# A change to a kernel

A Trainium2 kernel in Tile for eight cores. Each change is traced through the code before it is run; then its result is given, and at the end why.

## The inputs

From the reference program:

~~~python
D_MODEL = 1024
BATCH = 1
SEQ = 1024
DEPTH = 1
HEAD_DIM = 64
A_GROUPS = 12
A_WIDTH = A_GROUPS * HEAD_DIM
A_CHUNK = 128
B_BLOCKS = 12
B_WIDTH = 768
B_BLOCK_DIM = B_WIDTH // B_BLOCKS
B_CONV = 4
RG_C = 8.0
C_HEADS = 12
C_WIDTH = C_HEADS * HEAD_DIM
C_CONFIGS = ((128, 1), (512, 4), (2048, 16))
ATT_BLOCK = 128
N_BUCKETS = 32
MAX_DISTANCE = 2048
N_BRANCH = 3
D_FF = 2816
FFN_CONV = 3
EPS = 1e-6
NEG_INF = -1e30
IN_COLS = 2 * A_WIDTH + 2 * B_WIDTH + 3 * C_WIDTH + N_BRANCH * D_MODEL
kernel_name = "hybrid_gated_parallel_mixers"
_first_inputs = setup_float32
~~~

The reference program's inputs, by name, type and shape, before any split over the cores:

~~~text
x: bfloat16 [1, 1024, 1024]
c: bfloat16 [1, 1024]
w_ada: bfloat16 [1, 1024, 6144]
b_ada: bfloat16 [1, 6144]
norm1: bfloat16 [1, 1024]
w_in: bfloat16 [1, 1024, 8448]
a_ln: bfloat16 [1, 768]
a_ws: bfloat16 [1, 12, 128, 128]
a_bs: bfloat16 [1, 12, 128]
b_conv_w: bfloat16 [1, 4, 768]
b_conv_b: bfloat16 [1, 768]
b_wa: bfloat16 [1, 12, 64, 64]
b_ba: bfloat16 [1, 768]
b_wx: bfloat16 [1, 12, 64, 64]
b_bx: bfloat16 [1, 768]
b_lam: bfloat16 [1, 768]
rel_table: bfloat16 [32, 12]
p_a: bfloat16 [1, 768, 1024]
p_b: bfloat16 [1, 768, 1024]
p_c: bfloat16 [1, 768, 1024]
w_out: bfloat16 [1, 1024, 1024]
norm2: bfloat16 [1, 1024]
f_wgate: bfloat16 [1, 1024, 2816]
f_wup: bfloat16 [1, 1024, 2816]
f_conv_w: bfloat16 [1, 3, 2816]
f_conv_b: bfloat16 [1, 2816]
f_wdown: bfloat16 [1, 2816, 1024]
final_norm: bfloat16 [1024]
~~~

## The kernel

This version passes the check below. Parts that the changes do not touch are left out, as marked.

~~~python
import math
import numpy as np
import ml_dtypes
import concourse.bass as bass
from concourse import mybir
BF = mybir.dt.bfloat16
F32 = mybir.dt.float32
AF = mybir.ActivationFunctionType
OP = mybir.AluOpType
C8 = ("core_a", "core_b", "hbm")
GROUPS = [list(range(8))]
EPS = 1e-6
U_LEN = 1152
def input_shard_spec():
    return {
        "x": (None, C8, None),
        "f_wgate": (None, None, C8),
        "f_wup": (None, None, C8),
        "f_conv_w": (None, None, C8),
        "f_conv_b": (None, C8),
    }
def _bucket(dist):
    max_exact = 16
    d = np.maximum(dist, 1).astype(np.float32)
    large = max_exact + (np.log(d / max_exact) / np.log(2048 / max_exact) * 16).astype(np.int32)
    large = np.minimum(large, 31)
    return np.where(dist < max_exact, dist, large).astype(np.int32)
def _consts():
    bf = ml_dtypes.bfloat16
    y = np.arange(U_LEN)
# ... lines 31 to 42 left out
    ident = np.eye(128, dtype=np.float32)
    tri = np.triu(np.ones((128, 128), np.float32))
    ind = np.zeros((128, 768), np.float32)
    for g in range(12):
        ind[g, g * 64:(g + 1) * 64] = 1.0
    ones = np.ones((128, 128), np.float32)
    main = np.concatenate([ident, tri, ones, ident[::-1]], axis=1).astype(bf)
    side = np.concatenate([oh, ind], axis=1)[:36].astype(bf)
    return main, side
def kernel(tc, ins, outs):
    nc = tc.nc
    main_c, side_c = _consts()
    main_d = nc.inline_tensor(main_c, name="main_tab")
    side_d = nc.inline_tensor(side_c, name="side_tab")
    u_d = nc.dram_tensor("u_scratch", [2, U_LEN], F32)
    g2_d = nc.dram_tensor("g2_scratch", [1024], F32)
    x = ins["x"]
    out = outs[0]
    w_in = ins["w_in"][0].rearrange("(k p) n -> p k n", p=128)
    w_ada = ins["w_ada"][0].rearrange("(p j) n -> p j n", j=8)
    g = nc.gpsimd
    sy = nc.sync
    def after(dma, on):
        tc.add_manual_dep(dma.ins, on.ins.name, mybir.DependencyInfo(mybir.DependencyClass.Sync, mybir.DependencyReason.DATA), reason="hold back")
        return dma
    def bcast(dst, src, name, **pat):
        with tc.collective(replica_groups=GROUPS, shared_outs=[dst], sems=1, stream=name) as cc:
            (recv,) = cc.sems
            n = cc.remote_dma_broadcast_einops(dst, src, remote_sem=recv, **pat)
            cc.wait_inc(recv, n, acquire=[dst])
            return cc.last_trigger
    def a2a(dst, src, name):
        pat = "R p S f -> S p R f" if len(dst.shape) == 3 else "R p S b f -> S p R b f"
        return bcast(dst, src, name, rearrange=pat)
    def ag(dst, src, name):
        pat = "R p f -> S p R f" if len(dst.shape) == 3 else "R p b f -> S p R b f"
        return bcast(dst, src, name, repeat=pat)
    with tc.sbuf_pool(name="pers", bufs=1) as pers, \
# ... lines 81 to 84 left out
        def mm_tile(shape=(128, 512), dt=F32):
            return psm.tile(list(shape), dt, name="mm", tag="mm")
        def big_tile(shape, dt=F32):
            return pss.tile(list(shape), dt, name="sps", tag="s")
        tcount = [0]
        def t_tile(shape, dt=F32, i=None):
            if i is None:
                tcount[0] += 1
                i = tcount[0] % 2
            return pst.tile(list(shape), dt, name="tps", tag=f"t{i}")
        xo = pers.tile([128, 1024], BF, name="xo")
        sy.dma_start(xo[:], x[0, :, :])
        con = pers.tile([128, 512], BF, name="con")
        sy.dma_start(con[:], main_d[:, :])
        cT = pers.tile([128, 8], BF, name="cT")
        nc.scalar.dma_start(cT[:], ins["c"][:, :].rearrange("o (p j) -> p (o j)", j=8))
        ident, tri, ones, flip = (con[:, i * 128:(i + 1) * 128] for i in range(4))
        vra = pers.tile([32, 128], BF, name="vra")
        vr = pers.tile([32, 128], BF, name="vr")
        nc.vector.memset(vra[:], 0.0)
        nc.vector.memset(vr[:], 0.0)
        nc.scalar.dma_start(vra[0:8, :], ins["norm1"][0].rearrange("(k p) -> k p", p=128))
        pidS = nc.sync.partition_id()
        hpS = pidS % 6
        bs = pers.tile([12, 128], BF, name="bs")
        vr2 = pers.tile([4, 384], BF, name="vr2")
        nc.vector.memset(vr2[:], 0.0)
        ind = pers.tile([12, 768], BF, name="ind")
        g.dma_start(vr2[0:3, 0:352], ins["f_conv_w"][0])
        g.dma_start(vr2[3:4, 0:352], ins["f_conv_b"][:, :])
        g.dma_start(vr[8:16, :], ins["norm2"][0].rearrange("(k p) -> k p", p=128))
        mhalf = pers.tile([128, 8], F32, name="mhalf")
        nc.vector.memset(mhalf[:], -0.5)
        epsc = pers.tile([128, 1], F32, name="epsc")
        nc.vector.memset(epsc[:], EPS)
        vca = pers.tile([128, 32], F32, name="vca")
        vc = pers.tile([128, 32], F32, name="vc")
        vf = pers.tile([128, 3, 4], F32, name="vf")
        adaL = pers.tile([128, 6], F32, name="adaL")
        ada1 = pers.tile([128, 8, 2], F32, name="ada1")
        ada2 = pers.tile([128, 8, 4], F32, name="ada2")
        adaf = ada2[:].rearrange("p r i -> p (r i)")
        G1, SH2, SC2, G2 = (adaf[:, 8 * i:8 * i + 8] for i in range(4))
        SH1, SC1 = (ada1[:].rearrange("p r i -> p (r i)")[:, 8 * i:8 * i + 8] for i in range(2))
        s1 = pers.tile([128, 8], F32, name="s1")
        s2 = pers.tile([128, 8], F32, name="s2")
        g1h = pers.tile([128, 8], F32, name="g1h")
        sp4 = pers.tile([128, 2], F32, name="sp4")
        hb = pers.tile([128, 2], F32, name="hb")
        xTo = pers.tile([128, 8, 128], F32, name="xTo")
        identf = pers.tile([128, 128], F32, name="identf")
        wsT = pers.tile([128, 12, 128], BF, name="wsT")
        BB = pers.tile([128, 2, 1024], F32, name="BB", tag="BB")
        relx = pers.tile([36, 2], BF, name="relx")
        wab = pers.tile([128, 2, 128], BF, name="wab")
        aln = pers.tile([128, 768], BF, name="aln")
        fnb = pers.tile([128, 1024], BF, name="fnb")
        qz = pers.tile([128, 2, 1024], BF, name="qz", tag="QZ")
        wp = pers.tile([128, 3, 6, 1024], BF, name="wp", tag="A")
        wo = pers.tile([128, 8, 1024], BF, name="wo", tag="WO")
        wg = pers.tile([128, 8, 352], BF, name="wg")
        wu = pers.tile([128, 8, 352], BF, name="wu")
        bdst = pers.tile([128, 8, 128], BF, name="bdst")
        cdst = pers.tile([128, 8, 128], BF, name="cdst")
        tr = pers.tile([128, 2, 1024], F32, name="tr", tag="TM")
        vln = pers.tile([128, 768], BF, name="vln")
        oa = pers.tile([128, 768], BF, name="oa")
        oT = pers.tile([128, 2, 6, 128], BF, name="oT")
        st6 = pers.tile([128, 2, 6], F32, name="st6")
        mv = pers.tile([128, 2], F32, name="mv")
        ra = pers.tile([128, 1], F32, name="ra")
        x0 = pers.tile([128, 1], F32, name="x0")
# ... lines 157 to 160 left out
        with tc.sbuf_pool(name="ph1", bufs=1) as ph1:
            xnT = ph1.tile([128, 8, 1024], BF, name="xnT")
            wB = [ph1.tile([128, 8, 128], BF, name=f"wB{j}", tag=f"wB{j}") for j in range(4)]
            wT = ph1.tile([128, 8, 320], BF, name="wT")
            wG = ph1.tile([128, 8, 384], BF, name="wG")
            wsn = ph1.tile([128, 12, 128], BF, name="wsn")
            cond = ph1.tile([128, 8], BF, name="cond")
            with tc.sbuf_pool(name="ph0", bufs=1) as ph0:
                wada = ph0.tile([128, 8, 256], BF, name="wada")
                sy.dma_start(wada[:], w_ada[:, :, bass.ds(pidS * 256, 256)])
                xA = [ph0.tile([128, 8, 4, 128], BF, name=f"xA{i}") for i in range(2)]
                def load_b(j):
                    return sy.dma_start(wB[j][:], w_in[:, :, bass.ds(hpS * 128 + 1536 + 768 * j, 128)])
                sy.dma_start(vra[8:10, :], ins["b_ada"][:, bass.ds(pidS * 256, 256)].rearrange("o (s c) -> (o s) c", c=128))
# ... lines 175 to 185 left out
                junk = ph0.tile([128, 1024], BF, name="junk")
                ssq = ph0.tile([128, 4], F32, name="ssq")
# ... lines 188 to 192 left out
                th = ph0.tile([128, 8], F32, name="th")
                nc.vector.tensor_scalar(th[:], cT[:], -80.0, None, op0=OP.max)
                nc.scalar.activation(th[:], th[:], AF.Exp, scale=-1.0)
                xs = ph0.tile([128, 1024], BF, name="xs")
# ... lines 197 to 200 left out
                xT = ph0.tile([128, 8, 128], BF, name="xT")
# ... lines 202 to 228 left out
                side = pers.tile([36, U_LEN], BF, name="side", tag="AD")
# ... lines 230 to 235 left out
                after(sy.dma_start(wT[:, :, 192:320], w_in[:, :, bass.ds(hpS * 128 + 4608, 128)]), last)
                def wpart(b, hf):
                    nm = ("p_a", "p_b", "p_c")[b]
                    return lambda: sy.dma_start(wp[:, b, 3 * hf:3 * hf + 3], ins[nm][0].rearrange("(k p) n -> p k n", p=128)[:, 3 * hf:3 * hf + 3])
                def wopart(hf):
                    return lambda: sy.dma_start(wo[:, 4 * hf:4 * hf + 4], ins["w_out"][0].rearrange("(k p) n -> p k n", p=128)[:, 4 * hf:4 * hf + 4])
                wada2 = []
                def load_ada2():
                    for j in range(4):
                        wada2.append(ph1.tile([128, 2, 512], BF, name=f"wadb{j}", tag=f"wB{j}"))
                        d = sy.dma_start(wada2[j][:], w_ada[:, 2 * j:2 * j + 2, bass.ds(pidS * 512 + 2048, 512)])
                    return d
                after(sy.dma_start(wG[:], w_in[:, :, bass.ds(pidS * 384 + 5376, 384)]), last)
                after(sy.dma_start(wsn[:], ins["a_ws"][0].rearrange("g t s -> t g s")), last)
                after(sy.dma_start(bs[:], ins["a_bs"][0]), last)
                after(sy.dma_start(ind[:], side_d[0:12, U_LEN:]), last)
                loads = [
                    lambda: sy.dma_start(aln[:], ins["a_ln"][0:1, :].broadcast_to([128, 768])),
                ] + [wpart(0, 0), wpart(0, 1), load_ada2] + [wpart(b, hf) for b in (1, 2) for hf in range(2)] + [wopart(0), wopart(1)] + [
                    lambda: sy.dma_start(wg[:], ins["f_wgate"][0].rearrange("(k p) n -> p k n", p=128)),
                    lambda: sy.dma_start(wu[:], ins["f_wup"][0].rearrange("(k p) n -> p k n", p=128)),
                    lambda: sy.dma_start(fnb[:], ins["final_norm"][:].unsqueeze(0).broadcast_to([128, 1024])),
                ]
                def more(inst, n=1):
                    for _ in range(n):
                        if loads:
                            after(loads.pop(0)(), inst)
                def modulate(k):
                    src = xA[k // 4][:, :, k % 4, :]
                    dst = xnT[:, k, :].rearrange("p (r t) -> p r t", t=128)
                    if k % 4 == 2:
                        nc.scalar.activation(dst, src, AF.Identity, bias=SH1[:, k:k + 1], scale=s1[:, k:k + 1])
                    else:
                        nc.vector.tensor_scalar(dst, src, s1[:, k:k + 1], SH1[:, k:k + 1], op0=OP.mult, op1=OP.add)
                us = pers.tile([2, U_LEN], F32, name="us", tag="GD")
                mx = ph1
                def proj(w, n):
                    ps = mm_tile()
                    for k in range(8):
                        nc.tensor.matmul(ps[:], lhsT=w[:, k, :], rhs=xnT[:, k, n * 512:(n + 1) * 512], start=k == 0, stop=k == 7)
                    return ps
                xp = mx.tile([128, 3 + 1024], BF, name="xp")
                nc.vector.memset(xp[:, 0:3], 0.0)
                bps = [mm_tile() for n in range(2)]
                for hf in range(2):
                    for k in range(4 * hf, 4 * hf + 4):
                        modulate(k)
                    for n in range(2):
                        for k in range(4 * hf, 4 * hf + 4):
                            nc.tensor.matmul(bps[n][:], lhsT=wB[0][:, k, :], rhs=xnT[:, k, n * 512:(n + 1) * 512], start=k == 0, stop=k == 7)
                vps = t_tile((128, 32), BF)
                nc.tensor.transpose(vps[:], vr[:], ident[0:32, 0:32])
                nc.vector.tensor_copy(vc[:], vps[:])
                ps = t_tile((128, 12), BF)
                for t in range(3):
                    nc.tensor.transpose(ps[:, 4 * t:4 * t + 4], vr2[:, t * 128:(t + 1) * 128], ident[0:4, 0:4])
                nc.vector.tensor_copy(vf[:].rearrange("p t j -> p (t j)"), ps[:])
                nc.vector.tensor_copy(identf[:], ident)
                for n in range(2):
                    nc.scalar.activation(xp[:, 3 + n * 512:3 + (n + 1) * 512], bps[n][:], AF.Copy)
                lm = ph0.tile([128, 4], F32, name="lm")
                nc.vector.tensor_scalar(lm[:, 0:1], vc[:, 29:30], -1.0, 0.0, op0=OP.mult, op1=OP.max)
                nc.vector.scalar_tensor_tensor(lm[:, 1:2], lm[:, 0:1], 2.0, vc[:, 29:30], op0=OP.mult, op1=OP.add)
                nc.scalar.activation(lm[:, 2:3], lm[:, 1:2], AF.Exp, scale=-1.0)
                nc.scalar.activation(lm[:, 3:4], lm[:, 2:3], AF.Ln, bias=1.0)
                nc.vector.tensor_tensor(lm[:, 0:1], lm[:, 0:1], lm[:, 3:4], op=OP.add)
                nc.vector.tensor_scalar(sp4[:, 0:1], lm[:, 0:1], 4.0, None, op0=OP.mult)
                nc.vector.tensor_scalar(sp4[:, 1:2], lm[:, 0:1], -4.0, None, op0=OP.mult)
                nc.vector.tensor_scalar(hb[:], vc[:, 27:29], 0.5, None, op0=OP.mult)
                nc.scalar.preload_act_table_set("exp_and_others")
            with tc.sbuf_pool(name="mix", bufs=1, reuse_waits="tile") as mx:
                xb = mx.tile([128, 1024], BF, name="xb")
                c1 = mx.tile([128, 1024], F32, name="c1")
                av = mx.tile([128, 1024], F32, name="av")
                c2, xi = tr[:, 0, :], tr[:, 1, :]
                kT = mx.tile([128, 1024], BF, name="kT")
                gb = mx.tile([128, 1024], BF, name="gb")
                asrc = mx.tile([128, 8, 192], BF, name="asrc")
                vv = mx.tile([128, 8, 2, 65], BF, name="vv")
                bsrc = mx.tile([128, 8, 128], BF, name="bsrc")
                csrc = mx.tile([128, 8, 128], BF, name="csrc")
                gsrc = mx.tile([128, 8, 3, 128], BF, name="gsrc")
# ... lines 318 to 352 left out
                for h in range(2):
                    g.dma_start(BB[:, h, :], bass.AP(u_d, h * U_LEN, [[1, 128], [1, 1024]]))
                def gate(b, n, chunk):
                    ps = mm_tile()
                    for k in range(8):
                        nc.tensor.matmul(ps[:], lhsT=wG[:, k, b * 128:(b + 1) * 128], rhs=xnT[:, k, n * 512:(n + 1) * 512], start=k == 0, stop=k == 7)
                        if chunk and k % 2 == 1 and k < 7:
                            yield .53
                    more(nc.scalar.activation(gsrc[:, 4 * n:4 * n + 4, b, :], ps[:].rearrange("p (s t) -> p s t", t=128), AF.Tanh, scale=0.5))
                    yield .53
                nc.scalar.activation(c1[:], c1[:], AF.Sqrt)
                nc.scalar.preload_act_table_set("gelu_apprx_tanh_and_others")
                adst = pers.tile([128, 8, 192], BF, name="adst", tag="AD")
                gdst = pers.tile([128, 8, 3, 128], BF, name="gdst", tag="GD")
# ... lines 367 to 378 left out
                SP_, PB, PT, ST, OPS = {}, {}, {}, {}, {}
                at = tc.sbuf_pool(name="att", bufs=2)
                with at as at:
                    def S(qb):
                        w = (qb + 1) * 128
                        for h in range(2):
                            sps = SP_[h] = big_tile((128, 1024))
                            for n in range(0, w, 512):
                                e = min(n + 512, w)
                                nc.tensor.matmul(sps[:, n:e], lhsT=qz[:, h, qb * 128:(qb + 1) * 128], rhs=kT[:, n:e], start=True, stop=True)
                    SBT = {}
                    def TT(qb, h):
                        w = (qb + 1) * 128
                        if h == 0:
                            ST[qb] = at.tile([128, 4], F32, name="st")
                        sb = SBT[h] = at.tile([128, 1024], F32, name="sb")
                        nc.vector.tensor_tensor_reduce(sb[:, 0:w], SP_[h][:, 0:w], BB[:, h, 896 - qb * 128:1024], 1.0, 3e38, OP.add, OP.min, ST[qb][:, h:h + 1])
                    def E(qb, h):
                        w = (qb + 1) * 128
                        pb = PB[h] = at.tile([128, 1024], BF, name=f"pb{h}", bufs=1)
                        return nc.scalar.activation(pb[:, 0:w], SBT[h][:, 0:w], AF.Exp, bias=ST[qb][:, h:h + 1], scale=-1.0)
                    def T(qb, h):
                        w = (qb + 1) * 128
                        tps = t_tile((128, 1024), BF, h)
                        for kb in range(qb + 1):
                            nc.tensor.transpose(tps[:, kb * 128:(kb + 1) * 128], PB[h][:, kb * 128:(kb + 1) * 128], ident)
                        pt = PT[h] = at.tile([128, 1024], BF, name=f"pt{h}", bufs=1)
                        if h == 0:
                            nc.scalar.activation(pt[:, 0:w], tps[:, 0:w], AF.Copy)
                        else:
                            nc.vector.tensor_copy(pt[:, 0:w], tps[:, 0:w])
                    def PV(qb):
                        ops = t_tile((128, 2, 65), F32, 0)
                        for h in range(2):
                            for kb in range(qb + 1):
                                nc.tensor.matmul(ops[:, h, :], lhsT=PT[h][:, kb * 128:(kb + 1) * 128], rhs=vv[:, kb, h, :], start=kb == 0, stop=kb == qb)
                        nc.vector.reciprocal(ST[qb][:, 2:4], ops[:, :, 64])
                        nc.vector.tensor_tensor(csrc[:, qb, :].rearrange("p (h e) -> p h e", h=2), ops[:, :, 0:64],
                                                ST[qb][:, 2:4].unsqueeze(2).broadcast_to([128, 2, 64]), op=OP.mult)
                    tm2 = []
                    def filler():
# ... lines 420 to 432 left out
                        for q in range(2):
# ... lines 434 to 436 left out
                            nc.vector.tensor_tensor(wsT[:, q * 6:q * 6 + 6, :], ps[:].rearrange("p (g t) -> p g t", t=128),
                                                    tri.unsqueeze(1).broadcast_to([128, 6, 128]), op=OP.mult)
                            yield .4
                        aps2 = mm_tile((128, 8))
                        for s in range(4):
                            for j in range(8):
                                nc.tensor.matmul(aps2[:, s:s + 1], lhsT=wada2[j // 2][:, j % 2, s * 128:(s + 1) * 128], rhs=cond[:, j:j + 1], start=j == 0, stop=j == 7)
                        nc.vector.tensor_tensor(adaL[:, 2:6], aps2[:, 0:4], vc[:, 18:22], op=OP.add)
                        ag(ada2[:], adaL[:, 2:6], "ada2")
                        g.dma_start(g2_d[:].rearrange("(k p) -> p k", p=128), G2)
                        yield .8
                        for i in range(2):
                            ps = mm_tile((128, 384))
                            nc.tensor.matmul(ps[:], lhsT=bs[:], rhs=ind[:, i * 384:(i + 1) * 384], start=True, stop=False)
                            for gg in range(6):
                                gi = i * 6 + gg
                                nc.tensor.matmul(ps[:, gg * 64:(gg + 1) * 64], lhsT=wsT[:, gi, :], rhs=vln[:, gi * 64:(gi + 1) * 64], start=False, stop=gg == 5)
                            nc.vector.tensor_tensor(oa[:, i * 384:(i + 1) * 384].rearrange("p (r c) -> p r c", c=96), ps[:].rearrange("p (r c) -> p r c", c=96), adst[:, 4 * i:4 * i + 4, 0:96], op=OP.mult)
                            yield .5
                        to_channels(0, lambda j: oa[:, j * 128:(j + 1) * 128], ident)
                        yield .5
                        mgt = pers.tile([128, 2, 8, 128], F32, name="mgt", tag="TM")
                        tm2.append(mgt)
                        for b in range(2):
                            src = oT[:, 0] if b == 0 else bdst[:]
                            for c in range(4):
# ... lines 463 to 470 left out
                                yield .8
                    def to_channels(i, src, perm):
                        ps = mm_tile((128, 768), BF)
                        for j in range(6):
                            nc.tensor.transpose(ps[:, j * 128:(j + 1) * 128], src(j), perm)
                        nc.vector.tensor_copy(oT[:, i].rearrange("p k t -> p (k t)"), ps[:])
                        return oT[:, i]
                    fl = filler()
                    def fill(us):
                        while us > 0:
                            c = next(fl, None)
                            if c is None:
                                return
                            us -= c
                    order = [7, 6, 5, 4, 0, 3, 1, 2]
                    for t in range(8):
# ... lines 487 to 491 left out
                        for k in range(8):
                            nc.tensor.matmul(ps[:], lhsT=xnT[:, k, t * 128:(t + 1) * 128], rhs=wT[:, k, :], start=k == 0, stop=k == 7)
                        i_ = nc.scalar.activation(asrc[:, t, :], ps[:, 0:192], AF.Gelu_apprx_tanh)
                        nc.scalar.activation(vv[:, t, :, 0:64], ps[:, 192:320].rearrange("p (h e) -> p h e", h=2), AF.Copy)
                        if t in (0, 3, 6):
                            more(i_)
                    nc.scalar.preload_act_table_set("exp_and_others")
                    a2a(adst[:], asrc[:], "A")
                    fill(1.0)
                    E(7, 0)
                    E(7, 1)
                    quota = [2.4, 2.2, 2.2, 2.0, 2.0, 2.0, 2.0, 2.0]
                    for i, qb in enumerate(order):
                        nx = order[i + 1] if i < 7 else None
                        if nx is not None:
                            S(nx)
                            TT(nx, 0)
                            TT(nx, 1)
                        fill(quota[i] * .5)
                        T(qb, 0)
                        T(qb, 1)
                        if nx is not None:
                            E(nx, 0)
                        fill(quota[i] * .25)
                        if nx is not None:
                            E(nx, 1)
                        fill(quota[i] * .25)
                        PV(qb)
                    a2a(cdst[:], csrc[:], "C")
                    fill(99)
                    mgt = tm2[0]
                    while loads:
                        more(last)
        with tc.sbuf_pool(name="ph2", bufs=1, reuse_waits="tile") as p2:
            mg = mgt[:, 0]
            tm = mgt[:, 1]
            mgb = p2.tile([128, 8, 128], BF, name="mgb")
            nc.vector.tensor_scalar(g1h[:], G1, 0.5, None, op0=OP.mult)
            nc.vector.scalar_tensor_tensor(s2[:], SC2, 1.0, vc[:, 8:16], op0=OP.add, op1=OP.mult)
            src = to_channels(1, lambda j: cdst[:, j, :], flip)
            def ctile(c):
                return (mm_tile if c % 2 == 0 else t_tile)((128, 2, 128))
            for c in range(4):
                ps = ctile(c)
                sl = slice(2 * c, 2 * c + 2)
                for m in range(2):
                    for k in range(6):
                        nc.tensor.matmul(ps[:, m, :], lhsT=wp[:, 2, k, (2 * c + m) * 128:(2 * c + m + 1) * 128], rhs=src[:, k, :], start=k == 0, stop=k == 5)
                nc.vector.scalar_tensor_tensor(tm[:, sl, :], gflat[:, 16 + 2 * c:18 + 2 * c, :], 1.0, ps[:], op0=OP.add, op1=OP.mult)
                nc.vector.tensor_tensor(mgb[:, sl, :], mg[:, sl, :], tm[:, sl, :], op=OP.add)
            x1s = pers.tile([128, 2, 1024], F32, name="x1s", tag="BB")
            x1T = x1s[:, 0].rearrange("p (k t) -> p k t", t=128)
            sq = p2.tile([128, 8, 128], BF, name="sq")
            warm = p2.tile([128, 2], F32, name="warm")
            nc.scalar.activation(warm[:, 0:1], g1h[:, 0:1], AF.Abs)
            nc.scalar.activation(warm[:, 1:2], warm[:, 0:1], AF.Sqrt)
            for c in range(4):
                ps = ctile(c)
                for m in range(2):
                    mm = 2 * c + m
                    for k in range(8):
                        nc.tensor.matmul(ps[:, m, :], lhsT=wo[:, k, mm * 128:(mm + 1) * 128], rhs=mgb[:, k, :], start=k == 0, stop=k == 7)
                for m in range(2):
                    mm = 2 * c + m
                    nc.vector.scalar_tensor_tensor(x1T[:, mm, :], ps[:, m, :], g1h[:, mm:mm + 1], xTo[:, mm, :], op0=OP.mult, op1=OP.add)
                nc.scalar.activation(sq[:, 2 * c:2 * c + 2, :], x1T[:, 2 * c:2 * c + 2, :], AF.Square)
            ps = mm_tile((128, 128))
            for k in range(8):
                nc.tensor.matmul(ps[:], lhsT=ones, rhs=sq[:, k, :], start=k == 0, stop=k == 7)
            r2 = p2.tile([128, 128], F32, name="r2")
            nc.scalar.activation(r2[:], ps[:], AF.Sqrt, bias=epsc[:], scale=1.0 / 1024)
            nc.vector.reciprocal(r2[:], r2[:])
            nc.scalar.activation(warm[:, 0:1], warm[:, 1:2], AF.Gelu_apprx_tanh)
            xn2s = p2.tile([128, 8, 128], BF, name="xn2s")
            xn2 = [pers.tile([128, 8, 4, 128], BF, name="xn2a", tag="WO"), p2.tile([128, 8, 4, 128], BF, name="xn2b")]
            g2b = pers.tile([128, 1024], F32, name="g2b", tag="QZ")
            g.dma_start(g2b[:], g2_d[:].unsqueeze(0).broadcast_to([128, 1024]))
            x1 = x1s[:, 1]
            for hf in range(2):
                ps = t_tile((128, 512))
                for m in range(4):
                    nc.tensor.transpose(ps[:, m * 128:(m + 1) * 128], x1T[:, hf * 4 + m, :], identf[:])
                nc.scalar.activation(x1[:, hf * 512:(hf + 1) * 512], ps[:], AF.Copy)
            for hf in range(2):
                sl = slice(4 * hf, 4 * hf + 4)
                nc.vector.tensor_tensor(tm[:, sl, :], x1T[:, sl, :], r2[:].unsqueeze(1).broadcast_to([128, 4, 128]), op=OP.mult)
                for k in range(4 * hf, 4 * hf + 4):
                    if k % 2 == 0:
                        nc.scalar.activation(xn2s[:, k, :], tm[:, k, :], AF.Identity, bias=SH2[:, k:k + 1], scale=s2[:, k:k + 1])
                    else:
                        nc.vector.tensor_scalar(xn2s[:, k, :], tm[:, k, :], s2[:, k:k + 1], SH2[:, k:k + 1], op0=OP.mult, op1=OP.add)
                trx = ag(xn2[hf][:], xn2s[:, sl, :], f"Y{hf}")
            wd = p2.tile([128, 3, 8, 1024], BF, name="wd")
            wdr = ins["f_wdown"][0].rearrange("(r c) n -> c r n", r=8)
            for t, pw in enumerate((128, 128, 96)):
                for q in range(2):
                    after(sy.dma_start(wd[0:pw, t, 4 * q:4 * q + 4], wdr[t * 128:t * 128 + pw, 4 * q:4 * q + 4]), trx)
            with tc.sbuf_pool(name="ffn", bufs=2) as fp:
                hdst = []
                for t, pw in enumerate((128, 128, 96)):
                    gp = fp.tile([128, 2 + 1024], BF, name="gp")
                    hs = p2.tile([128, 8, 128], BF, name=f"hs{t}")
                    hd = p2.tile([128, 8, 128], BF, name=f"hd{t}")
                    hdst.append(hd)
                    if pw < 128:
                        nc.gpsimd.memset(hs[96:128], 0.0)
                    nc.vector.memset(gp[:, 0:2], 0.0)
                    for n in range(2):
                        sl = slice(n * 512, (n + 1) * 512)
                        pgu = [mm_tile(), big_tile((128, 512))]
                        for wi, wt in enumerate((wg, wu)):
                            for k in range(8):
                                nc.tensor.matmul(pgu[wi][0:pw, :], lhsT=wt[:, k, t * 128:t * 128 + pw], rhs=xn2[k // 4][:, 4 * n:4 * n + 4, k % 4, :], start=k == 0, stop=k == 7)
                            if wi == 0:
                                nc.scalar.activation(gp[0:pw, 2 + n * 512:2 + (n + 1) * 512], pgu[0][0:pw, :], AF.Copy)
                        cv = fp.tile([128, 512], F32, name="cv")
                        ge = fp.tile([128, 512], BF, name="ge")
                        nc.vector.tensor_scalar(cv[0:pw, :], gp[0:pw, 2 + n * 512:514 + n * 512], vf[0:pw, t, 2:3], None, op0=OP.mult)
                        nc.vector.scalar_tensor_tensor(cv[0:pw, :], gp[0:pw, 1 + n * 512:513 + n * 512], vf[0:pw, t, 1:2], cv[0:pw, :], op0=OP.mult, op1=OP.add)
                        nc.vector.scalar_tensor_tensor(cv[0:pw, :], gp[0:pw, n * 512:512 + n * 512], vf[0:pw, t, 0:1], cv[0:pw, :], op0=OP.mult, op1=OP.add)
                        nc.scalar.activation(ge[0:pw, :], cv[0:pw, :], AF.Gelu_apprx_tanh, bias=vf[0:pw, t, 3:4])
                        nc.vector.tensor_tensor(hs[0:pw, 4 * n:4 * n + 4, :].rearrange("p s t -> p (s t)"), ge[0:pw, :], pgu[1][0:pw, :], op=OP.mult)
                    a2a(hd[:], hs[:], f"H{t}")
                yps = [t_tile((128, 512), F32, n) for n in range(2)]
                for t, pw in enumerate((128, 128, 96)):
                    for n in range(2):
                        for r in range(8):
                            nc.tensor.matmul(yps[n][:], lhsT=hdst[t][0:pw, r, :], rhs=wd[0:pw, t, r, n * 512:(n + 1) * 512], start=t == 0 and r == 0, stop=t == 2 and r == 7)
                x2 = tm[:].rearrange("p k t -> p (k t)")
                sqj = mg[:, 0:4, :].rearrange("p k t -> p (k t)")
                sf = p2.tile([128, 4], F32, name="sf")
                for n in range(2):
                    sl = slice(n * 512, (n + 1) * 512)
                    nc.vector.tensor_tensor(x2[:, sl], yps[n][:], g2b[:, sl], op=OP.mult)
                    nc.vector.tensor_tensor(x2[:, sl], x2[:, sl], x1[:, sl], op=OP.add)
                    nc.scalar.activation(sqj, x2[:, sl], AF.Square, accum_out=sf[:, n:n + 1])
                nc.vector.tensor_scalar(sf[:, 2:3], sf[:, 0:1], sf[:, 1:2], 1.0 / 1024, op0=OP.add, op1=OP.mult)
                nc.vector.tensor_scalar(sf[:, 2:3], sf[:, 2:3], EPS, None, op0=OP.add)
                g.tensor_tensor(sf[:, 3:4], sf[:, 2:3], mhalf[:, 0:1], op=OP.pow)
                yo = p2.tile([128, 1024], BF, name="yo")
                fin = pers.tile([128, 8, 1024], BF, name="fin", tag="A")
                for n in range(2):
                    sl = slice(n * 512, (n + 1) * 512)
                    nc.vector.scalar_tensor_tensor(yo[:, sl], x2[:, sl], sf[:, 3:4], fnb[:, sl], op0=OP.mult, op1=OP.mult)
                ag(fin[:], yo[:], "F")
                sy.dma_start(out=out[0].rearrange("(r p) d -> p r d", p=128), in_=fin[:])
~~~

## The check

Each version is built for the chip and then run in the instruction-level simulator with its race detector on. The run must end, and the outputs must be finite and agree with the reference within bounds. A version can fail by a data race, a semaphore race, a deadlock, NaN or inf, wrong values, a read of memory that it has not written, or a refusal by the build. The simulator fills memory that was never written with NaN and refuses most reads of bytes that still belong to an earlier tile. Tile gives a tile its slot at its first write; tiles of one tag take their slots in the order in which the code first writes them, while other ready work may be reordered; a deadlock over slots is found when the kernel is built.

## Change 1, to the kernel above

~~~diff
--- before.py
+++ after.py
@@ -55,7 +55,6 @@
     main_d = nc.inline_tensor(main_c, name="main_tab")
     side_d = nc.inline_tensor(side_c, name="side_tab")
     u_d = nc.dram_tensor("u_scratch", [2, U_LEN], F32)
-    g2_d = nc.dram_tensor("g2_scratch", [1024], F32)
     x = ins["x"]
     out = outs[0]
     w_in = ins["w_in"][0].rearrange("(k p) n -> p k n", p=128)
@@ -112,6 +111,7 @@
         ind = pers.tile([12, 768], BF, name="ind")
         g.dma_start(vr2[0:3, 0:352], ins["f_conv_w"][0])
         g.dma_start(vr2[3:4, 0:352], ins["f_conv_b"][:, :])
+        g.dma_start(vr[0:8, :], ins["final_norm"][:].rearrange("(k p) -> k p", p=128))
         g.dma_start(vr[8:16, :], ins["norm2"][0].rearrange("(k p) -> k p", p=128))
         mhalf = pers.tile([128, 8], F32, name="mhalf")
         nc.vector.memset(mhalf[:], -0.5)
@@ -132,13 +132,11 @@
         sp4 = pers.tile([128, 2], F32, name="sp4")
         hb = pers.tile([128, 2], F32, name="hb")
         xTo = pers.tile([128, 8, 128], F32, name="xTo")
-        identf = pers.tile([128, 128], F32, name="identf")
         wsT = pers.tile([128, 12, 128], BF, name="wsT")
         BB = pers.tile([128, 2, 1024], F32, name="BB", tag="BB")
         relx = pers.tile([36, 2], BF, name="relx")
         wab = pers.tile([128, 2, 128], BF, name="wab")
         aln = pers.tile([128, 768], BF, name="aln")
-        fnb = pers.tile([128, 1024], BF, name="fnb")
         qz = pers.tile([128, 2, 1024], BF, name="qz", tag="QZ")
         wp = pers.tile([128, 3, 6, 1024], BF, name="wp", tag="A")
         wo = pers.tile([128, 8, 1024], BF, name="wo", tag="WO")
@@ -254,7 +252,6 @@
                 ] + [wpart(0, 0), wpart(0, 1), load_ada2] + [wpart(b, hf) for b in (1, 2) for hf in range(2)] + [wopart(0), wopart(1)] + [
                     lambda: sy.dma_start(wg[:], ins["f_wgate"][0].rearrange("(k p) n -> p k n", p=128)),
                     lambda: sy.dma_start(wu[:], ins["f_wup"][0].rearrange("(k p) n -> p k n", p=128)),
-                    lambda: sy.dma_start(fnb[:], ins["final_norm"][:].unsqueeze(0).broadcast_to([128, 1024])),
                 ]
                 def more(inst, n=1):
                     for _ in range(n):
@@ -290,7 +287,6 @@
                 for t in range(3):
                     nc.tensor.transpose(ps[:, 4 * t:4 * t + 4], vr2[:, t * 128:(t + 1) * 128], ident[0:4, 0:4])
                 nc.vector.tensor_copy(vf[:].rearrange("p t j -> p (t j)"), ps[:])
-                nc.vector.tensor_copy(identf[:], ident)
                 for n in range(2):
                     nc.scalar.activation(xp[:, 3 + n * 512:3 + (n + 1) * 512], bps[n][:], AF.Copy)
                 lm = ph0.tile([128, 4], F32, name="lm")
@@ -443,7 +439,6 @@
                                 nc.tensor.matmul(aps2[:, s:s + 1], lhsT=wada2[j // 2][:, j % 2, s * 128:(s + 1) * 128], rhs=cond[:, j:j + 1], start=j == 0, stop=j == 7)
                         nc.vector.tensor_tensor(adaL[:, 2:6], aps2[:, 0:4], vc[:, 18:22], op=OP.add)
                         ag(ada2[:], adaL[:, 2:6], "ada2")
-                        g.dma_start(g2_d[:].rearrange("(k p) -> p k", p=128), G2)
                         yield .8
                         for i in range(2):
                             ps = mm_tile((128, 384))
@@ -500,7 +495,7 @@
                     fill(1.0)
                     E(7, 0)
                     E(7, 1)
-                    quota = [2.4, 2.2, 2.2, 2.0, 2.0, 2.0, 2.0, 2.0]
+                    quota = [1.8, 1.6, 1.6, 1.4, 1.4, 1.3, 1.3, 1.3]
                     for i, qb in enumerate(order):
                         nx = order[i + 1] if i < 7 else None
                         if nx is not None:
@@ -520,6 +515,26 @@
                     a2a(cdst[:], csrc[:], "C")
                     fill(99)
                     mgt = tm2[0]
+                    sh2 = pers.tile([128, 8, 2], BF, name="sh2")
+                    sh2f = pers.tile([128, 8], F32, name="sh2f")
+                    bgu = pers.tile([128, 3, 2], F32, name="bgu")
+                    gbias = pers.tile([128, 3], F32, name="gbias")
+                    wsum = pers.tile([128, 3], F32, name="wsum")
+                    nc.vector.tensor_copy(sh2[:, :, 0], SH2)
+                    nc.vector.tensor_tensor(sh2f[:], SH2, sh2[:, :, 0], op=OP.subtract)
+                    nc.vector.tensor_copy(sh2[:, :, 1], sh2f[:])
+                    bps = big_tile((128, 3, 2, 2))
+                    nc.vector.memset(bps[:], 0.0)
+                    for t, pw in enumerate((128, 128, 96)):
+                        for wi, wt in enumerate((wg, wu)):
+                            for k in range(8):
+                                nc.tensor.matmul(bps[0:pw, t, wi, :], lhsT=wt[:, k, t * 128:t * 128 + pw], rhs=sh2[:, k, :], start=k == 0, stop=k == 7)
+                    nc.vector.tensor_copy(bgu[:], bps[:, :, :, 0])
+                    nc.vector.tensor_tensor(bgu[:], bgu[:], bps[:, :, :, 1], op=OP.add)
+                    nc.vector.tensor_tensor(wsum[:], vf[:, :, 0], vf[:, :, 1], op=OP.add)
+                    nc.vector.tensor_tensor(wsum[:], wsum[:], vf[:, :, 2], op=OP.add)
+                    nc.vector.tensor_tensor(wsum[:], wsum[:], bgu[:, :, 0], op=OP.mult)
+                    nc.vector.tensor_tensor(gbias[:], wsum[:], vf[:, :, 3], op=OP.add)
                     while loads:
                         more(last)
         with tc.sbuf_pool(name="ph2", bufs=1, reuse_waits="tile") as p2:
@@ -539,12 +554,12 @@
                         nc.tensor.matmul(ps[:, m, :], lhsT=wp[:, 2, k, (2 * c + m) * 128:(2 * c + m + 1) * 128], rhs=src[:, k, :], start=k == 0, stop=k == 5)
                 nc.vector.scalar_tensor_tensor(tm[:, sl, :], gflat[:, 16 + 2 * c:18 + 2 * c, :], 1.0, ps[:], op0=OP.add, op1=OP.mult)
                 nc.vector.tensor_tensor(mgb[:, sl, :], mg[:, sl, :], tm[:, sl, :], op=OP.add)
-            x1s = pers.tile([128, 2, 1024], F32, name="x1s", tag="BB")
-            x1T = x1s[:, 0].rearrange("p (k t) -> p k t", t=128)
+            x1T = pers.tile([128, 8, 128], F32, name="x1T", tag="BB")
+            xn2 = pers.tile([128, 4, 8, 256], BF, name="xn2", tag="A")
+            r2b = p2.tile([128, 8, 128], F32, name="r2b")
             sq = p2.tile([128, 8, 128], BF, name="sq")
-            warm = p2.tile([128, 2], F32, name="warm")
-            nc.scalar.activation(warm[:, 0:1], g1h[:, 0:1], AF.Abs)
-            nc.scalar.activation(warm[:, 1:2], warm[:, 0:1], AF.Sqrt)
+            ys = p2.tile([128, 8, 128], BF, name="ys")
+            nc.scalar.preload_act_table_set("natural_log_exp_and_others")
             for c in range(4):
                 ps = ctile(c)
                 for m in range(2):
@@ -554,33 +569,20 @@
                 for m in range(2):
                     mm = 2 * c + m
                     nc.vector.scalar_tensor_tensor(x1T[:, mm, :], ps[:, m, :], g1h[:, mm:mm + 1], xTo[:, mm, :], op0=OP.mult, op1=OP.add)
+                    if m == 0:
+                        nc.scalar.activation(ys[:, mm, :], x1T[:, mm, :], AF.Copy, scale=s2[:, mm:mm + 1])
+                    else:
+                        nc.vector.tensor_scalar(ys[:, mm, :], x1T[:, mm, :], s2[:, mm:mm + 1], None, op0=OP.mult)
+                ag(xn2[:, c], ys[:, 2 * c:2 * c + 2, :].rearrange("p k t -> p (k t)"), f"Y{c}")
                 nc.scalar.activation(sq[:, 2 * c:2 * c + 2, :], x1T[:, 2 * c:2 * c + 2, :], AF.Square)
             ps = mm_tile((128, 128))
             for k in range(8):
                 nc.tensor.matmul(ps[:], lhsT=ones, rhs=sq[:, k, :], start=k == 0, stop=k == 7)
             r2 = p2.tile([128, 128], F32, name="r2")
-            nc.scalar.activation(r2[:], ps[:], AF.Sqrt, bias=epsc[:], scale=1.0 / 1024)
-            nc.vector.reciprocal(r2[:], r2[:])
-            nc.scalar.activation(warm[:, 0:1], warm[:, 1:2], AF.Gelu_apprx_tanh)
-            xn2s = p2.tile([128, 8, 128], BF, name="xn2s")
-            xn2 = [pers.tile([128, 8, 4, 128], BF, name="xn2a", tag="WO"), p2.tile([128, 8, 4, 128], BF, name="xn2b")]
-            g2b = pers.tile([128, 1024], F32, name="g2b", tag="QZ")
-            g.dma_start(g2b[:], g2_d[:].unsqueeze(0).broadcast_to([128, 1024]))
-            x1 = x1s[:, 1]
-            for hf in range(2):
-                ps = t_tile((128, 512))
-                for m in range(4):
-                    nc.tensor.transpose(ps[:, m * 128:(m + 1) * 128], x1T[:, hf * 4 + m, :], identf[:])
-                nc.scalar.activation(x1[:, hf * 512:(hf + 1) * 512], ps[:], AF.Copy)
-            for hf in range(2):
-                sl = slice(4 * hf, 4 * hf + 4)
-                nc.vector.tensor_tensor(tm[:, sl, :], x1T[:, sl, :], r2[:].unsqueeze(1).broadcast_to([128, 4, 128]), op=OP.mult)
-                for k in range(4 * hf, 4 * hf + 4):
-                    if k % 2 == 0:
-                        nc.scalar.activation(xn2s[:, k, :], tm[:, k, :], AF.Identity, bias=SH2[:, k:k + 1], scale=s2[:, k:k + 1])
-                    else:
-                        nc.vector.tensor_scalar(xn2s[:, k, :], tm[:, k, :], s2[:, k:k + 1], SH2[:, k:k + 1], op0=OP.mult, op1=OP.add)
-                trx = ag(xn2[hf][:], xn2s[:, sl, :], f"Y{hf}")
+            nc.scalar.activation(r2[:], ps[:], AF.Ln, bias=epsc[:], scale=1.0 / 1024)
+            nc.scalar.activation(r2[:], r2[:], AF.Exp, scale=-0.5)
+            trx = ag(r2b[:], r2[:], "r2")
+            nc.scalar.preload_act_table_set("gelu_apprx_tanh_and_others")
             wd = p2.tile([128, 3, 8, 1024], BF, name="wd")
             wdr = ins["f_wdown"][0].rearrange("(r c) n -> c r n", r=8)
             for t, pw in enumerate((128, 128, 96)):
@@ -595,43 +597,64 @@
                     hdst.append(hd)
                     if pw < 128:
                         nc.gpsimd.memset(hs[96:128], 0.0)
-                    nc.vector.memset(gp[:, 0:2], 0.0)
+                    nc.vector.tensor_scalar(gp[:, 0:2], bgu[:, t, 0:1].broadcast_to([128, 2]), -1.0, None, op0=OP.mult)
                     for n in range(2):
                         sl = slice(n * 512, (n + 1) * 512)
                         pgu = [mm_tile(), big_tile((128, 512))]
                         for wi, wt in enumerate((wg, wu)):
                             for k in range(8):
-                                nc.tensor.matmul(pgu[wi][0:pw, :], lhsT=wt[:, k, t * 128:t * 128 + pw], rhs=xn2[k // 4][:, 4 * n:4 * n + 4, k % 4, :], start=k == 0, stop=k == 7)
+                                nc.tensor.matmul(pgu[wi][0:pw, :], lhsT=wt[:, k, t * 128:t * 128 + pw], rhs=xn2[:, k // 2, 4 * n:4 * n + 4, (k % 2) * 128:(k % 2) * 128 + 128], start=k == 0, stop=k == 7)
+                            pv = pgu[wi][0:pw, :].rearrange("p (s t) -> p s t", t=128)
                             if wi == 0:
-                                nc.scalar.activation(gp[0:pw, 2 + n * 512:2 + (n + 1) * 512], pgu[0][0:pw, :], AF.Copy)
+                                nc.vector.tensor_tensor(gp[0:pw, 2 + n * 512:2 + (n + 1) * 512].rearrange("p (s t) -> p s t", t=128), pv, r2b[0:pw, 4 * n:4 * n + 4, :], op=OP.mult)
                         cv = fp.tile([128, 512], F32, name="cv")
                         ge = fp.tile([128, 512], BF, name="ge")
-                        nc.vector.tensor_scalar(cv[0:pw, :], gp[0:pw, 2 + n * 512:514 + n * 512], vf[0:pw, t, 2:3], None, op0=OP.mult)
+                        up = fp.tile([128, 512], BF, name="up")
+                        nc.scalar.activation(cv[0:pw, :], gp[0:pw, 2 + n * 512:514 + n * 512], AF.Copy, scale=vf[0:pw, t, 2:3])
                         nc.vector.scalar_tensor_tensor(cv[0:pw, :], gp[0:pw, 1 + n * 512:513 + n * 512], vf[0:pw, t, 1:2], cv[0:pw, :], op0=OP.mult, op1=OP.add)
                         nc.vector.scalar_tensor_tensor(cv[0:pw, :], gp[0:pw, n * 512:512 + n * 512], vf[0:pw, t, 0:1], cv[0:pw, :], op0=OP.mult, op1=OP.add)
-                        nc.scalar.activation(ge[0:pw, :], cv[0:pw, :], AF.Gelu_apprx_tanh, bias=vf[0:pw, t, 3:4])
-                        nc.vector.tensor_tensor(hs[0:pw, 4 * n:4 * n + 4, :].rearrange("p s t -> p (s t)"), ge[0:pw, :], pgu[1][0:pw, :], op=OP.mult)
+                        nc.scalar.activation(ge[0:pw, :], cv[0:pw, :], AF.Gelu_apprx_tanh, bias=gbias[0:pw, t:t + 1])
+                        nc.vector.tensor_tensor(up[0:pw, :].rearrange("p (s t) -> p s t", t=128), pv, r2b[0:pw, 4 * n:4 * n + 4, :], op=OP.mult)
+                        nc.vector.scalar_tensor_tensor(hs[0:pw, 4 * n:4 * n + 4, :].rearrange("p s t -> p (s t)"), up[0:pw, :], bgu[0:pw, t, 1:2], ge[0:pw, :], op0=OP.add, op1=OP.mult)
                     a2a(hd[:], hs[:], f"H{t}")
-                yps = [t_tile((128, 512), F32, n) for n in range(2)]
-                for t, pw in enumerate((128, 128, 96)):
-                    for n in range(2):
-                        for r in range(8):
-                            nc.tensor.matmul(yps[n][:], lhsT=hdst[t][0:pw, r, :], rhs=wd[0:pw, t, r, n * 512:(n + 1) * 512], start=t == 0 and r == 0, stop=t == 2 and r == 7)
-                x2 = tm[:].rearrange("p k t -> p (k t)")
-                sqj = mg[:, 0:4, :].rearrange("p k t -> p (k t)")
-                sf = p2.tile([128, 4], F32, name="sf")
-                for n in range(2):
-                    sl = slice(n * 512, (n + 1) * 512)
-                    nc.vector.tensor_tensor(x2[:, sl], yps[n][:], g2b[:, sl], op=OP.mult)
-                    nc.vector.tensor_tensor(x2[:, sl], x2[:, sl], x1[:, sl], op=OP.add)
-                    nc.scalar.activation(sqj, x2[:, sl], AF.Square, accum_out=sf[:, n:n + 1])
-                nc.vector.tensor_scalar(sf[:, 2:3], sf[:, 0:1], sf[:, 1:2], 1.0 / 1024, op0=OP.add, op1=OP.mult)
-                nc.vector.tensor_scalar(sf[:, 2:3], sf[:, 2:3], EPS, None, op0=OP.add)
-                g.tensor_tensor(sf[:, 3:4], sf[:, 2:3], mhalf[:, 0:1], op=OP.pow)
-                yo = p2.tile([128, 1024], BF, name="yo")
-                fin = pers.tile([128, 8, 1024], BF, name="fin", tag="A")
-                for n in range(2):
-                    sl = slice(n * 512, (n + 1) * 512)
-                    nc.vector.scalar_tensor_tensor(yo[:, sl], x2[:, sl], sf[:, 3:4], fnb[:, sl], op0=OP.mult, op1=OP.mult)
-                ag(fin[:], yo[:], "F")
-                sy.dma_start(out=out[0].rearrange("(r p) d -> p r d", p=128), in_=fin[:])
+                nc.scalar.preload_act_table_set("natural_log_exp_and_others")
+                fin = [pers.tile([64, 8, 1024], BF, name="fin0", tag="WO"), p2.tile([64, 8, 1024], BF, name="fin1")]
+                for q in range(2):
+                    tk = slice(64 * q, 64 * q + 64)
+                    yps = [(t_tile((128, 4, 64), F32, i) if q == 0 else mm_tile((128, 4, 64))) for i in range(2)]
+                    x2T = fp.tile([128, 8, 64], F32, name="x2T")
+                    x2f = fp.tile([128, 8, 64], BF, name="x2f")
+                    sq2 = fp.tile([128, 8, 64], BF, name="sq2")
+                    sp = big_tile((64, 1))
+                    op_ = big_tile((64, 1024), BF)
+                    sf = p2.tile([64, 1], F32, name=f"sf{q}")
+                    yo = fp.tile([64, 1024], BF, name="yo")
+                    def down(m, ts):
+                        for t in ts:
+                            pw = (128, 128, 96)[t]
+                            for r in range(8):
+                                nc.tensor.matmul(yps[m // 4][:, m % 4, :], lhsT=wd[0:pw, t, r, m * 128:(m + 1) * 128], rhs=hdst[t][0:pw, r, tk], start=t == 0 and r == 0, stop=t == 2 and r == 7)
+                    def post(m):
+                        nc.vector.scalar_tensor_tensor(x2T[:, m, :], yps[m // 4][:, m % 4, :], G2[:, m:m + 1], x1T[:, m, tk], op0=OP.mult, op1=OP.add)
+                        nc.vector.tensor_scalar(x2f[:, m, :], x2T[:, m, :], vc[:, m:m + 1], None, op0=OP.mult)
+                        if m % 4 == 3:
+                            nc.scalar.activation(sq2[:, m - 3:m + 1, :], x2T[:, m - 3:m + 1, :], AF.Square)
+                    def turn(m):
+                        nc.tensor.transpose(op_[:, m * 128:(m + 1) * 128], x2f[:, m, :], ident)
+                        nc.tensor.matmul(sp[:], lhsT=sq2[:, m, :], rhs=ones[:, 0:1], start=m == 0, stop=m == 7)
+                    if q == 0:
+                        for m in range(8):
+                            down(m, (0, 1, 2))
+                            post(m)
+                    else:
+                        for m in range(8):
+                            down(m, (0, 1, 2))
+                            post(m)
+                    for m in range(8):
+                        turn(m)
+                    nc.scalar.activation(sf[:], sp[:], AF.Ln, bias=epsc[0:64, :], scale=1.0 / 1024)
+                    nc.scalar.activation(sf[:], sf[:], AF.Exp, scale=-0.5)
+                    nc.vector.tensor_scalar(yo[:, 0:512], op_[:, 0:512], sf[:], None, op0=OP.mult)
+                    nc.scalar.activation(yo[:, 512:], op_[:, 512:], AF.Copy, scale=sf[:])
+                    ag(fin[q][:], yo[:], f"F{q}")
+                    sy.dma_start(out=out[0].rearrange("(r b p) d -> b p r d", b=2, p=64)[q], in_=fin[q][:])
~~~

### Trace

1. The hunks in the diff's order.
 - `g2_d` goes; DRAM only.
 - `vr[0:8, :]` receives `final_norm`, which reaches `vc[:, 0:8]`.
 - `identf` and `fnb` leave `pers`, with the `fnb` load, the `identf` copy and the `g2_d` store.
 - `quota` shrinks.
 - `sh2`, `sh2f`, `bgu`, `gbias`, `wsum` join `pers`; `bps` takes PSUM tag `s`.
 - `x1T` takes tag `BB`, `xn2` tag `A`; `r2b` and `ys` join `ph2`; four Y broadcasts and an `r2` broadcast replace two Y broadcasts; `xn2a`, `xn2b`, `xn2s`, `g2b`, `warm` go.
 - The FFN scales by `r2b`, folds the shift into `bgu` and `gbias`, and adds `up`.
 - The tail works in two token halves: `fin0` on tag `WO`, `fin1` in `ph2`, and `x2T`, `x2f`, `sq2`, `yo` in `ffn`.

2. Do rows 0..7 of `vr` have another user? `nc.vector.memset(vr[:], 0.0)` precedes the DMA, and the other printed load fills 8:16. `vps` transposes all 32 rows into `vc`. The tail's `vc[:, m:m + 1]` for m=0..7 is therefore `final_norm[m*128 + p]`, the layout of `x2f`. Lines elsewhere that could fill `vr` are left out, and the printed reads `8:16`, `18:22`, `27:30` do not overlap 0..7.

3. Is the shift algebra right? `xn2` carries `ys = s2*x1`, unnormalised and without the shift. The gate value is `gp = ps*r2b`, and the omitted bias per row is `bgu`. The convolution over three taps adds `bgu*(w0+w1+w2)`, which is `wsum`, plus the convolution bias. At the left edge the original padding is 0; now `gp[:, 0:2] = -bgu`, so padding plus bias is 0. The up path adds `bgu[..., 1:2]` before multiplying by `ge`. The split of SH2 into a bf16 value and a remainder keeps precision. The algebra holds.

4. Does `bps` accumulate correctly? `bps` is 12 fp32 per partition, one bank. Each (t, wi) group runs k=0..7 to its end before the next starts, so a later `start` clears bits only of finished groups; the Trainium skill's PSUM page says that bits, not data, are cleared. For t=2 only partitions 0..95 are written, and the memset supplies zeros for 96..127. Both later vector reads take one PSUM operand each. Closed.

5. Are `wg` and `wu` loaded before `bps` reads them? `while loads: more(last)` stands after these matmuls. `loads` now has 1+3+4+2+2 = 12 entries. If all six (b, n) gates run, they pop six, and `if t in (0, 3, 6)` pops three: nine known, leaving `wopart(1)`, `wg`, `wu` unless other calls of `more` stand in the lines left out. Those lines decide it (318 to 352 and part of filler are not printed). This stays open as a possible read of unwritten tiles.

6. Are the pool tags large enough? `xn2` is 4*8*256*2 = 16384 bytes against `wp` 3*6*1024*2 = 36864. `x1T` is 4096 against 8192. `fin0` is 16384 against `wo` 16384. Each first write stands in the code after the last printed read of the former tile of its tag: `wp` ends in the projection loop before Y0, `wo` in the x1 loop before F0.

7. Does SBUF still hold it all in phase 2? `ph2` has 24 KiB of `ffn` inside it, so a byte sum per partition is needed, padded to 32 bytes. First the version before the change.
 - `pers`: xo 2048, con 1024, cT 32, vra and vr 512, bs 256, vr2 768, ind 1536 make 6176. The columns mhalf, epsc, vca, vc, vf, adaL, ada1, ada2, s1, s2, g1h, sp4, hb add 768: 6944. xTo 4096, identf 512, wsT 3072, BB 8192, relx 32, wab 512, aln 1536, fnb 2048, QZ 4096 give 31040. A 36864, WO 16384, wg and wu 11264, bdst and cdst 4096, TM 8192 give 107840. vln and oa 3072, oT 3072, st6, mv, ra, x0 160, AD 3072 and GD 6144 give 123360.
 - `ph2`: mgb 2048, sq 2048, warm 32, r2 512, xn2s 2048, xn2b 8192, wd 49152, hs and hd 12288, sf 32, yo 2048: 78400.
 - `ffn`, two buffers each: gp 4160, cv 4096, ge 2048: 10304.
 - Sum 212064. The Trainium skill's SBUF page gives 224 KiB active less 16 KiB of descriptor scratch, 212992 bytes. It fits with about 800 to spare, before any tile in lines 157 to 160.

8. The same sum after the change.
 - `pers`: 123360 less 2560 for identf and fnb, plus 5*32: 120960.
 - `ph2`: mgb 2048, r2b 4096, sq 2048, ys 2048, r2 512, wd 49152, hs and hd 12288, fin1 16384, sf0 and sf1 64: 88640.
 - `ffn`: gp 4160, cv 4096, ge 2048, up 2048, x2T 4096, x2f 2048, sq2 2048, yo 4096: 24640.
 - Sum 234240, which is 21248 over 212992 and even 4864 over the 229376 bytes of active SRAM.

9. Could some of that not coexist? `ffn` is opened inside `ph2`, and `fin1` is taken from `p2` while `fp` is open. `ph1` and `mix` have closed, so they are not counted. Tiles in `p2` carry distinct names, hence distinct tags with one slot each; `mgb`, `sq`, `ys` and `r2` are not shared with later tiles. The `ffn` tiles of the FFN (`gp`, `cv`, `ge`, `up`) and of the tail have different names too. The QZ slot, freed of `g2b`, is still 4096 bytes in `pers`. Nothing printed merges the slots, so the overflow stands.

10. Remaining places. `yps` groups run one after another within a bank. `sp` and `op_` are separate PSUM tiles, so the transposes and the sum matmul do not share a bank. `pv` after the `wi` loop is the up tile, as `up` needs. In `yo`, `op_[:, 0:512]` is read on VectorE and the rest on ScalarE in one bank; Tile orders same-bank accesses of two engines. No GpSimd instruction gains a PSUM operand.

11. Weighing. Step 5 is possible but rests on unprinted lines, and would show when the kernel is traced or run. Step 8 holds on every schedule: about 229 KiB of slots against 208 KiB. The forecast is that the build refuses the kernel for lack of SBUF space when the `ph2` and `ffn` pools are placed.

Verdict before the run: the build refuses it (chance of passing: 6 in 100).

### Result

The version was refused by the build.

~~~text
ValueError: Not enough space for pool "ffn" with 24.0625 kb per partition, max_allocated=0 in MemoryType.SB. There was 3.15625 kb per partition left
Pool allocated at kernel.py:666
~~~

## Trying a fix

Step 8 found this: its 24640 bytes for "ffn" are the message's 24.0625 kb; only 3.15625 kb, 3232 bytes, remain, 21408 short. `fin1`, `r2b` and `ys` can reuse expired slots A, QZ and AD, freeing 22528. In case step 5's `wg`/`wu` loads are late, `while loads` moves ahead of `bps`.

~~~diff
--- before.py
+++ after.py
@@ -516,4 +516,6 @@
                     fill(99)
                     mgt = tm2[0]
+                    while loads:
+                        more(last)
                     sh2 = pers.tile([128, 8, 2], BF, name="sh2")
                     sh2f = pers.tile([128, 8], F32, name="sh2f")
@@ -536,6 +538,4 @@
                     nc.vector.tensor_tensor(wsum[:], wsum[:], bgu[:, :, 0], op=OP.mult)
                     nc.vector.tensor_tensor(gbias[:], wsum[:], vf[:, :, 3], op=OP.add)
-                    while loads:
-                        more(last)
         with tc.sbuf_pool(name="ph2", bufs=1, reuse_waits="tile") as p2:
             mg = mgt[:, 0]
@@ -557,7 +557,7 @@
             x1T = pers.tile([128, 8, 128], F32, name="x1T", tag="BB")
             xn2 = pers.tile([128, 4, 8, 256], BF, name="xn2", tag="A")
-            r2b = p2.tile([128, 8, 128], F32, name="r2b")
+            r2b = pers.tile([128, 8, 128], F32, name="r2b", tag="QZ")
             sq = p2.tile([128, 8, 128], BF, name="sq")
-            ys = p2.tile([128, 8, 128], BF, name="ys")
+            ys = pers.tile([128, 8, 128], BF, name="ys", tag="AD")
             nc.scalar.preload_act_table_set("natural_log_exp_and_others")
             for c in range(4):
@@ -619,5 +619,5 @@
                     a2a(hd[:], hs[:], f"H{t}")
                 nc.scalar.preload_act_table_set("natural_log_exp_and_others")
-                fin = [pers.tile([64, 8, 1024], BF, name="fin0", tag="WO"), p2.tile([64, 8, 1024], BF, name="fin1")]
+                fin = [pers.tile([64, 8, 1024], BF, name="fin0", tag="WO"), pers.tile([64, 8, 1024], BF, name="fin1", tag="A")]
                 for q in range(2):
                     tk = slice(64 * q, 64 * q + 64)
~~~

The space left for "ffn" becomes 3232 + 22528 = 25760 bytes against 24640, so 1120 remain, and no `pers` slot grows. `qz`, `adst` and `xn2` have their last printed reads before the first writes of `r2b`, `ys` and `fin1`, so the tag order closes no cycle. The risk is a second fault behind the refusal: the untested shift folding, the half-token tail, or the added broadcasts. That risk is moderate. Chance of passing: 66 in 100.

The patched version passed the check.

The pass confirms that the three moved tiles make the pools fit and that reusing tags `A`, `QZ` and `AD` raises no race or deadlock in the simulator; the patched version was not run on a chip. The patch cures the shortage and keeps the change, giving up only the slots' independence. Moving `while loads` rests on left-out lines and was not tested alone. `TM`, unused in the tail, could hold `x2T`.

## Why change 1 failed

The rule is the pools' capacity check, with the tag rule: a tile without `tag=` takes its name as its tag, each tag costs its largest tile times `bufs`, and a nested pool adds to those still open. Before the change the tail kept `x2` and `sqj` in the slot of `mgt`, and `fin` on tag `A`, so `ffn` held only `gp`, `cv` and `ge`.

On a chip. The build refuses this version, so no program exists and nothing reaches a chip.

The trace in hindsight. The forecast was right. Step 8 decided it, with step 9 ruling out shared slots. Its `ffn` total matches the message exactly, while its overflow, 21248 over 212992, is 160 bytes below the real shortage. Step 5 rested on whether left-out lines call `more`. The patched version issues any remaining loads before the `bps` matmuls. The pass agrees with the shift, PSUM group and tag-size checks of steps 3, 4 and 6.

To carry over. When a change adds or enlarges tiles in any SBUF pool, sum all SBUF pools open at the same time per partition, counting each tag (the tile's name where no `tag=` is given) once, at its largest tile times `bufs`, and compare with about 208 KiB.
